# A change to a kernel

A Trainium2 kernel in raw Bass. Each change is traced through the code before it is run; then its result is given, and at the end why.

## The inputs

From the reference program:

~~~python
D_MODEL = 1024
BATCH = 1
SEQ = 256
DEPTH = 2
GRID_W = 64
CTX_LEN = 256
D_MIX = D_MODEL
HEAD_DIM = 64
ATT_W = D_MIX // 2
N_HEADS = ATT_W // HEAD_DIM
N_KV_HEADS = 2
GQA_GROUP = N_HEADS // N_KV_HEADS
KV_W = N_KV_HEADS * HEAD_DIM
CONV_W = D_MIX // 4
FOUR_W = D_MIX - ATT_W - CONV_W
FOUR_HEADS = 4
FOUR_HEAD_DIM = FOUR_W // FOUR_HEADS
CONV_K = 31
WINDOW = 128
BLOCK = 128
ROPE_BASE = 10000.0
EPS = 1e-6
NEG_INF = -1e30
SPLITS = (ATT_W, KV_W, KV_W, ATT_W, CONV_W, CONV_W, CONV_W, FOUR_W, FOUR_W)
IN_W = ATT_W + 2 * KV_W + ATT_W + 3 * CONV_W + 2 * FOUR_W
DEPTH_2 = 1
ROPE_THETA = 10000.0
RMS_EPS = 1e-6
Q_BLOCK = 128
A_HEADS = 8
A_KV_HEADS = 2
IDX_HEADS = 4
IDX_DIM = 64
TOPK_MAX = 256
B_PATTERNS = ((128, 1), (512, 4), (2048, 16))
B_N_GROUPS = 3
B_HEADS = 8
MEM_LEN = 256
M_HEADS = 4
M_HEAD_DIM = 128
BRANCH_WIDTH = 512
N_BRANCHES = 3
MOE_GROUPS = 4
EXPERTS_PER_GROUP = 4
N_EXPERTS = 16
MOE_TOPK = 2
EXPERT_HIDDEN = 512
IN_WIDTH = 6212
def setup_inputs(seed=0):
    out = dict(first_inputs(seed))
    for name, value in second_inputs(seed + 1).items():
        if name != "x":
            out[name + "_2"] = value
    return out
def setup_inputs(seed=0):
    import zlib
    import numpy as np
    out = dict(_drawn_inputs(seed))
    spreads = {}
    factors = {'attn_sink': 8.0,
     'conv_b': 3.333,
     'conv_ln_g': 4.75,
     'conv_ln_b': 3.989,
     'b_four': 4.503,
     'g_mem_2': 8.0,
     'b_gate_2': 2.725,
     'b_group_2': 29.84,
     'b_sub_2': 43.792,
     'g_final_2': 7.774,
     'g_ffn_2': 6.942}
    for name, (base, spread) in spreads.items():
        noise = np.random.default_rng([zlib.crc32(name.encode()), seed]).standard_normal(out[name].shape)
        drawn = base * np.exp(spread * noise) if base else spread * noise
        out[name] = jnp.asarray(drawn.astype(out[name].dtype))
    for name, factor in factors.items():
        out[name] = (out[name] * factor).astype(out[name].dtype)
    return out
~~~

## The kernel

This version passes the check below. Parts that the changes do not touch are left out, as marked.

~~~python
from contextlib import ExitStack
import numpy as np
import concourse.bass as bass
from concourse import mybir
ALU = mybir.AluOpType
ACT = mybir.ActivationFunctionType
AX = mybir.AxisListType
F32 = mybir.dt.float32
P = 128
D = 1024
KT = D // P
SEQ = 256
TT = SEQ // P
DEPTH = 2
# ... lines 15 to 22 left out
CB, CA, KK, VV, QQ, FU, GA, GC, GF = 0, 2, 4, 5, 6, 10, 12, 16, 18
# ... lines 24 to 32 left out
FIRST1 = [CB, CB + 1, CA, CA + 1, *ROPED1, GF, VV, FU, FU + 1, GF + 1]
TILES1 = [t for t in FIRST1 if t not in (VV, FU, FU + 1)]
GATES = IN1 - len(FIRST1)
FIRST_PAIRED = (4 + FIRST1.index(KK)) // 2
# ... lines 37 to 39 left out
LAG = {"l0": 2, "l1": 2, "abm": 2}
HELD = 6
# ... lines 42 to 72 stand in the diff
G_PART, G_READ, G_ADDED = V_PART + 7 * 3, V_READ + 5 * 3, V_ADDED + 3 * 3
G_WEIGHTS, G_TOKENS = V_WEIGHTS + 4 * 3, V_TOKENS + 4
# ... lines 75 to 77 left out
MIX_ORDER = (6, 7, 4, 5, 0, 1, 2, 3)
FIRST_IN2 = (4 + 14 + 4 * 8 + 6 + 2 * (KT + 2) + IN1) // 2
# ... lines 80 to 85 stand in the diff
UNIT = 2
SLOTS = 6
BASE = PADDED // UNIT
# ... lines 89 to 124 left out
N_C1 = _n
# ... lines 126 to 177 left out
def build(nc, w_stream, ada_in, x_in, mem_in, cols_in, wfour_in, wsmall_in, c0_in, c1_in, c2_in, slots_in, mv_kept, mem_kept, slots, rows, out):
    ctx = ExitStack()
    with ctx:
        def sb(name, shape):
            return ctx.enter_context(nc.sbuf_tensor(name, shape, F32))
        def sem(name):
            return ctx.enter_context(nc.semaphore(name))
        ring = sb("ring", [P, SLOTS, UNIT, KT * P])
        X = sb("X", [P, 2, KT, SEQ])
        H = sb("H", [P, 2, KT, SEQ])
        PR = sb("PR", [P, 2 * IN1, SEQ])
        UN = sb("UN", [P, 4352])
        Y = sb("Y", [P, 16, SEQ])
        NB = sb("NB", [P, 2048])
# ... lines 192 to 205 left out
        CW = sb("CW", [P, 4096])
# ... lines 207 to 228 left out
        P1 = PR.rearrange("p (t s) n -> p t s n", s=2)
# ... lines 230 to 247 left out
        E1 = PR.rearrange("p t n -> p (t n)")
        TK = E1[:, 0:2048].rearrange("p (t n) -> p t n", t=TT)
        TE = E1[:, 2048:3072].rearrange("p (k n) -> p k n", k=KT)
        SG = E1[:, 3072:3584]
        HT = c0[:, C0["ones_d"][0]:C0["tri"][1]].rearrange("p (k n) -> p k n", k=4)
        YS = E1[:, 4608:5632]
        SEL = E1[:, 5632:5888].rearrange("p (t n) -> p t n", t=TT)
        PX = E1[:, 5888:5888 + TT * EC].rearrange("p (t n) -> p t n", t=TT)
        MK1 = E1[:, 6032:6064].rearrange("p (t n) -> p t n", t=TT)
        CN = E1[:, 6064:6072]
        SW = X1[:, 0:256].rearrange("p (t n) -> p t n", t=TT)
        SWT = X1[:, 256:512]
        XT = H[:, 0, :, :].rearrange("p k n -> p (k n)").rearrange("p (t n) -> p t n", t=TT)
        YG = [Y.rearrange("p t n -> p (t n)")[:, q * D:(q + 1) * D] for q in range(4)]
        XG = YG[2].rearrange("p (t n) -> p t n", t=TT)
# ... lines 263 to 274 stand in the diff
        spare = [P1[:, t:t + 2, 1, :] for t in (0, 2, QQ, QQ + 2, FU, GA, GA + 2, GA + 4)]
        spare += [X1[:, QUARTER * q:QUARTER * (q + 1)].rearrange("p (a n) -> p a n", a=2) for q in range(4)]
        S_OUT += [spare[3 * n:3 * n + 3] for n in range(4)]
        V_T = [SP[:, 3072 * g:3072 * (g + 1)].rearrange("p (q k n) -> p q k n", q=3, k=4) for g in range(2)]
        V_T = [[x[:, q, :, :] for q in range(3)] for x in V_T]
        V_T.append([x.rearrange("p (k n) -> p k n", k=4) for x in (MORE[:, 0:1024], MORE[:, 1024:2048], X1[:, 1024:2048])])
        V_S = H[:, 1, :, :].rearrange("p k n -> p (k n)").rearrange("p (q k n) -> p q k n", q=4, k=4)
        G_S = [MORE[:, 512 * q:512 * (q + 1)] for q in range(4)] + [X1[:, 1024:1536], X1[:, 1536:2048]]
        G_S = [G_S[0:3], G_S[3:6]]
        M_S = [[E1[:, 512 * (3 * x + q):512 * (3 * x + q + 1)] for q in range(3)] for x in range(2)]
        G_T = NB.rearrange("p (q k n) -> p q k n", q=4, k=4)
# ... lines 286 to 303 left out
        sc = ctx.enter_context(nc.psum_tensor("sc", [P, 2, 1024], F32))
# ... lines 305 to 314 left out
        ada_landed = [sem(f"ada_landed{b}") for b in range(ADA_BLOCKS)]
# ... lines 316 to 334 left out
        lin_ready, lin_taken = sem("lin_ready"), sem("lin_taken")
# ... lines 336 to 338 left out
        fill_ready, fill_taken, gates_act, gated = (sem(n) for n in ("fill_ready", "fill_taken", "gates_act", "gated"))
# ... lines 340 to 343 left out
        roped, conv_done, conv_sq, conv_norm, conv_act, four_even, four_odd = (
            sem(n) for n in ("roped", "conv_done", "conv_sq", "conv_norm", "conv_act", "four_even", "four_odd"))
        weights_mixed, tokens_mixed, half_in = (sem(n) for n in ("weights_mixed", "tokens_mixed", "half_in"))
        quarter_made, quarter_read, quarter_added = (sem(n) for n in ("quarter_made", "quarter_read", "quarter_added"))
# ... lines 348 to 352 left out
        shifted = {n: sem(f"shifted_{n}") for n in ("l0", "l1")}
        four_ready, four_taken = sem("four_ready"), sem("four_taken")
# ... lines 355 to 375 left out
        def t1(name):
            return cb[:, slice(*C1[name])]
        def t2(name):
# ... lines 379 to 384 stand in the diff
        def out_half(x, p, s):
            return x[:, :, 0, s * P:(s + 1) * P] if p >= 4 else x[:, :, s, :]
# ... lines 387 to 391 left out
        def v_banks(g):
            return sc[:, g % 2, 0:SEQ], sc[:, g % 2, 512:512 + SEQ], aux[g % 2][:, 0:SEQ]
        def b_banks(c, x):
            a, b = 512 * (c % 2), 512 * ((c + 1) % 2)
            return sc[:, x, a:a + P], aux[x][:, 0:P], sc[:, x, b:b + P]
        def b_at(c, x, product):
            return B_PART + 14 * c + {1: 1, 2: 3, 6: 5, 5: 7, 7: 9, 3: 11, 4: 13}[product] + x
# ... lines 399 to 427 left out
        def item(q, ks, mask, vs, bank, scale, sink=None, to=None, qs=None):
# ... lines 429 to 483 left out
        turn = {}
        T_LAST = {}
        V_TURN = {}
        block = ctx.enter_context(nc.Block())
        @block.tensor
        def _(pe):
# ... lines 490 to 534 left out
            def unit_of_pair():
                u = at["block"] // UNIT
                at["block"] += UNIT
                at["owed"], at["open"] = at["owed"] + at["open"], 0
                pe.wait_ge(unit_in[u % SLOTS], 16 * (u // SLOTS + 1))
                return ring[:, u % SLOTS, :, :]
            def quarter(dst, left, right, start=True):
                for i in range(4):
                    part = left[:, i * P:(i + 1) * P] if len(left.shape) == 2 else left[:, i // 2, i % 2 * P:i % 2 * P + P]
                    m = mm(dst, part, right[:, i, :], start=start and i == 0, stop=i == 3, skip_group_check=True)
                    if i < 3:
                        frees(m)
                return m
            def paired_in(n):
                w, (s1, s2, s4) = unit_of_pair(), S_IN[n]
                lo, hi = LO_HI
                t1, t3, t2, t4 = T_IN
                alpha, beta, gamma = in_banks(n)
                if n < 2:
                    pe.wait_ge(open_taken, n + 1)
                    pe.wait_ge(aux_taken, at["aux"])
                    pe.wait_ge(fill_taken, ADA_BLOCKS)
                else:
                    pe.wait_ge(quarter_read, 5 * (n - 1))
                    pe.wait_ge(quarter_added, 3 * (n - 1))
                quarter(alpha, w[:, 0, lo], H[:, 0, 0:4, :]).then_inc(quarter_made, 1)
                quarter(beta, w[:, 0, hi], H[:, 0, 4:8, :]).then_inc(quarter_made, 1)
# ... lines 562 to 564 left out
                quarter(alpha, s2, t2, start=False).then_inc(quarter_made, 1)
                quarter(gamma, s1, t1).then_inc(quarter_made, 1)
                pe.wait_ge(quarter_read, 5 * n + 2)
                quarter(alpha, w[:, 1, lo], t3, start=False).then_inc(quarter_made, 1)
                pe.wait_ge(quarter_read, 5 * n + 3)
                pe.wait_ge(weights_mixed, 4 * n + 4)
                quarter(gamma, s4, H[:, 1, 4:8, :], start=False).then_inc(quarter_made, 1)
                pe.wait_ge(quarter_read, 5 * n + 4)
                pe.wait_ge(tokens_mixed, 4)
                quarter(alpha, w[:, 1, hi], t4, start=False).then_inc(quarter_made, 1)
                at["owed"] += 1
            def paired_out(first_p):
                couple = (first_p, first_p + 1)
                hi, lo = LO_HI
                layer = first_p // 4
                t1, t3, t2, t4 = T_OUT[layer]
                first, second = (out_half(YB, first_p, a) for a in range(2))
                w = {}
                for p in couple:
                    assert at["block"] // UNIT == FIRST_OUT[layer] + p % 4
                    w[p] = unit_of_pair()
                    if p % 4 >= 2:
                        pe.wait_ge(quarter_read, OUT_READ + out_at(p - 2, 4))
# ... lines 588 to 593 stand in the diff
                pe.wait_ge(gated, KT * layer + 4)
                for p in couple:
                    for i in (0, 1):
                        m = mm(out_banks(p)[0], w[p][:, 0, lo][:, i * P:(i + 1) * P], first[:, 4 + i, :], start=False, stop=i == 1,
                               skip_group_check=True)
                        if i == 0:
# ... lines 600 to 639 stand in the diff
                        if k0 == 0:
                            filling["w"] = block_of_weights()
                        for k in range(k0, k0 + PER_STEP[layer]):
                            m = mm(bank[:, 0:ns * SEQ], filling["w"][:, k, :], H[:, 0:ns, k, :],
# ... lines 644 to 646 left out
                    if k0 + PER_STEP[layer] == KT:
                        m.then_inc(fill_ready, 1)
                if layer == 0 and i in ADA_TURNS:
                    c = ADA_TURNS[i]
                    pe.wait_ge(fill_taken, ADA_BLOCKS + FILLS[0].index(("ada", c)) + 1)
                    ada_turned(c, SQ[:, c - 1, :])
            def mean_squares(*names):
# ... lines 654 to 656 left out
                for x, bank in enumerate(banks):
                    mm(bank[:, 0:SEQ], t0("ones_d"), SA[:, x * SEQ:(x + 1) * SEQ], start=True, stop=True).then_inc(lin_ready, 1)
# ... lines 659 to 688 left out
            def token_tiles(key, tiles, after_all=None):
                w = [unit_of_weights() for _ in range(2)]
                for n, (src, tt, width) in enumerate(tiles):
                    bank = lin_bank((*key, n))
                    last = after_all is None and n == len(tiles) - 1
# ... lines 694 to 700 left out
                    m.then_inc(lin_ready, 1)
# ... lines 702 to 893 left out
            def paired_values(g):
                lo, hi = (unit_of_weights() for _ in range(2))
                s1, s3, s2, s4 = (V_S[:, q, :, :] for q in range(4))
                t1, t2, t4 = V_T[g]
# ... lines 898 to 920 left out
            def paired_queries(c):
                lo, hi = LO_HI
                s1, s3, s2, s4 = (V_S[:, q, :, :] for q in range(4))
# ... lines 924 to 993 left out
            def paired_gates(c):
                lo, hi = LO_HI
                h11, h12 = H[:, 0, 0:4, 0:P], H[:, 0, 0:4, P:SEQ]
                h21, h22 = H[:, 0, 4:8, 0:P], H[:, 0, 4:8, P:SEQ]
                t1, t3, t2, t4 = (G_T[:, q, :, :] for q in range(4))
# ... lines 999 to 1067 left out
            def paired_merged():
                lo, hi = LO_HI
                h11, h12, h21, h22 = (H[:, 1, k:k + 4, a:a + P] for k in (0, 4) for a in (0, P))
                t1, t3, t2, t4 = (G_T[:, q, :, :] for q in range(4))
# ... lines 1072 to 1140 left out
            one, before = t0("tri")[:, P:2 * P], t0("tri")[:, 0:P]
# ... lines 1142 to 1323 left out
        def _(act):
# ... lines 1325 to 1332 left out
            def half_turned(bank):
                n = ropes[0]
                ropes[0] += 1
                if n >= 2:
                    act.wait_ge(roped, n - 1)
# ... lines 1338 to 1367 left out
            def attention(name, between):
# ... lines 1369 to 1371 left out
                for p in range(n_pairs + lag + 1):
                    between(2 * p)
                    for x in range(2):
# ... lines 1375 to 1382 left out
                        if p < n_pairs:
                            it, g = items[2 * p + x], first[name] + 2 * p + x
                            act.wait_ge(bias_ready, g + 1)
                            lo = 1
                            if it["sink"] is not None:
                                sinks += 1
                                act.wait_ge(sink_in, sinks)
                                lo = 0
                            n, buf = S_of(g)
                            e = buf[:, lo:1 + it["w"]]
# ... lines 1393 to 1395 left out
            def drain(n):
                return {2 * n + 1: MIX_ORDER[0:2], 2 * n + 3: MIX_ORDER[2:4], 2 * n + 5: MIX_ORDER[4:]}
# ... lines 1398 to 1403 stand in the diff
                    if what == "ada":
                        fn(SQ[:, x - 1, :], bank, ACT.Copy).then_inc(fill_taken, 1)
                    else:
                        ns = 2 - layer
                        fn(P1[:, GA + x, 0:ns, :], bank[:, 0:ns * SEQ], ACT.Copy).then_inc(fill_taken, 1)
# ... lines 1409 to 1416 left out
            fn(RV[:, 0, :], sc[:, 0, 0:TT], ACT.Sqrt, bias=col("eps")).then_inc(first_root, 1)
            fn(RT[:, 0, :], sc[:, 0, 256:512], ACT.Sqrt, bias=col("eps")).then_inc(mem_root, 1)
# ... lines 1419 to 1421 left out
            fn(RS[:, :], sc[:, 1, 0:512], ACT.Sqrt, bias=col("eps")).then_inc(first_root, 1)
            def ada_block(b):
                act.wait_ge(fill_ready, b + 1)
                fn(S1[:, b, 1:513], sc[:, b % 2, 512:1024], ACT.Copy).then_inc(fill_taken, 1)
# ... lines 1426 to 1429 left out
            for b in range(ADA_BLOCKS):
                act.wait_ge(mod_ready, b + 1)
                for k in (2 * b, 2 * b + 1):
                    act.wait_ge(normed["l0"], 2 * k + 2)
                    fn(H[:, 1, k, :], H[:, 1, k, :], ACT.Identity, bias=MOD[:, 0, k, 1:2], scale=GS[:, k, 1:2]).then_inc(shifted["l0"], 1)
# ... lines 1435 to 1444 left out
            def memory_again():
                act.dma_start(H[:, 1, :, :].rearrange("p k n -> p (k n)"), mem_kept).then_inc(keys_in, 16)
            def copied_keys(layer):
                for x in range(2):
                    act.wait_ge(keys_ready, 2 * layer + x + 1)
                    fn(PR[:, AT[MK + 2 * layer + x], :], sc[:, x, 0:SEQ], ACT.Copy).then_inc(keys_taken, 1)
            def paired_in(n):
# ... lines 1452 to 1454 left out
                fn(P1[:, t, 0, :], alpha, ACT.Copy).then_inc(quarter_read, 1)
                if n:
                    act.wait_ge(quarter_read, 5 * n)
                    half_turned(P1[:, PAIRED[n - 1][1], 0, :]).then_inc(half_in, 1)
                act.wait_ge(quarter_made, 7 * n + 3)
                fn(P1[:, t, 1, :], alpha, ACT.Copy).then_inc(quarter_read, 1)
                act.wait_ge(quarter_made, 7 * n + 4)
                if n >= 2:
                    act.wait_ge(quarter_added, 3 * (n - 2) + 2)
                fn(SA[:, n % 2 * SEQ:(n % 2 + 1) * SEQ], gamma, ACT.Copy).then_inc(quarter_read, 1)
                act.wait_ge(quarter_made, 7 * n + 5)
                fn(P1[:, u, 1, :], alpha, ACT.Copy).then_inc(quarter_read, 1)
                act.wait_ge(quarter_added, 3 * n + 1)
                half_turned(P1[:, t, 0, :]).then_inc(half_in, 1)
                act.wait_ge(quarter_made, 7 * n + 7)
                fn(P1[:, u, 0, :], alpha, ACT.Copy).then_inc(quarter_read, 1)
            for layer in range(DEPTH):
# ... lines 1472 to 1480 left out
                if layer == 1:
                    copied_keys(0)
                    for t in (CB, CB + 1):
                        take()
                        act.wait_ge(lin_taken, turn[L, t] + 1)
                        fn(P1[:, t, 0, :], P1[:, t, 0, :], ACT.Sigmoid).then_inc(glu_gates, 1)
                for t in TILES1[2:] if layer == 1 else TILES1:
# ... lines 1488 to 1505 left out
                    if layer == 0 and t == GF:
                        for l in range(DEPTH):
                            act.wait_ge(four_ready, l + 1)
                            fn(WF[:, l, 0, :, :].rearrange("p f n -> p (f n)"), sc[:, l, 512:1024], ACT.Copy).then_inc(four_taken, 1)
                            fn(WF[:, l, 1, :, :].rearrange("p f n -> p (f n)"), take()[:, :], ACT.Copy).then_inc(lin_taken, 1)
                    if layer == 0 and t in (CA, CA + 1):
                        act.wait_ge(open_ready, t - CA + 1)
                        fn(P1[:, t, 0:2, :], sc[:, t - CA, 0:512], ACT.Copy).then_inc(open_taken, 1)
# ... lines 1514 to 1519 left out
                    ins = fn(P1[:, t, 0:n, :], bank, ACT.Sigmoid if t < CA else ACT.Copy)
# ... lines 1521 to 1529 left out
                gate_steps = drain(len(STAGES[L]) // 2)
                def between(i):
# ... lines 1532 to 1542 stand in the diff
                                v_ = CV[:, t, 0:ns, :]
                                fn(v_, v_, ACT.Silu, bias=col(f"ln_b{layer}", t), scale=col(f"ln_g{layer}", t)).then_inc(conv_act, 1)
                        g = P1[:, GA + k, 0:ns, :]
# ... lines 1546 to 1551 left out
            for k in range(KT):
# ... lines 1553 to 1555 left out
                elif k == 0:
# ... lines 1557 to 1565 left out
            for t in range(IN2):
                if t == AV:
                    fn(SQ[:, 0, 0:SEQ], take()[:, 0:SEQ], ACT.Copy).then_inc(lin_taken, 1)
                elif BV <= t < BV + 12:
                    if t % 4 == 0:
# ... lines 1571 to 1578 left out
                        if g >= 2:
                            act.wait_ge(quarter_added, V_ADDED + 3 * (g - 2) + 2)
# ... lines 1581 to 1585 left out
                elif t in COUPLES:
# ... lines 1587 to 1590 left out
                    act.wait_ge(lin_taken, turn["in2", t - 1] + 1)
# ... lines 1592 to 1596 left out
                    for x in range(2):
                        act.wait_ge(quarter_made, b_at(c, x, 5))
                        if c:
                            act.wait_ge(quarter_added, b_added(c - 1, x, 5))
# ... lines 1601 to 1607 left out
                    for x in range(2):
                        act.wait_ge(quarter_added, b_added(c, x, 3))
# ... lines 1610 to 1735 left out
        def _(pool):
# ... lines 1737 to 1739 left out
            def mixed(n, u, lo, hi, to):
                w = ring[:, u % SLOTS, :, :]
                pool.wait_ge(unit_in[u % SLOTS], 16 * (u // SLOTS + 1))
                w11, w12, w21, w22 = w[:, 0, lo], w[:, 0, hi], w[:, 1, lo], w[:, 1, hi]
                if len(to[0].shape) == 3:
                    w11, w12, w21, w22 = (x.rearrange("p (a n) -> p a n", a=2) for x in (w11, w12, w21, w22))
                nc.gpsimd.tensor_tensor(to[0], w21, w22, ALU.add).then_inc(weights_mixed, 1)
                pool.wait_ge(weights_mixed, 4 * n + 1)
                nc.gpsimd.tensor_tensor(w21, w11, w21, ALU.subtract).then_inc(weights_mixed, 1)
                nc.gpsimd.tensor_tensor(to[1], to[0], w11, ALU.subtract).then_inc(weights_mixed, 1)
                pool.wait_ge(weights_mixed, 4 * n + 3)
                nc.gpsimd.tensor_tensor(to[2], w12, to[1], ALU.subtract).then_inc(weights_mixed, 1)
            for n in range(len(PAIRED)):
                pool.wait_ge(fill_ready, 3 if n == 0 else 4)
                if n == 0:
                    pool.wait_ge(normed["l0"], 4 * 3)
                    pool.wait_ge(shifted_x, 2 * 3)
# ... lines 1757 to 1776 stand in the diff
            pool.wait_ge(tokens_in, 16)
            pool.wait_ge(rows_in, 1)
# ... lines 1779 to 1799 left out
        def _(dve):
            v = nc.vector
            at = {"aux": 0, "step": 0, "sq": 0}
            def step(ins):
                at["step"] += 1
                ins.then_inc(dve_step, 1)
                return at["step"]
            def after(n):
                dve.wait_ge(dve_step, n)
# ... lines 1809 to 1826 left out
            def norm_both(layer):
                L = f"l{layer}"
                for streams in NORM_ORDER[layer]:
                    dve.wait_ge(lin_taken, turn[f"norm{streams[-1]}"] + 1)
# ... lines 1831 to 1881 left out
            def attention(name, between=lambda i: None):
# ... lines 1883 to 1895 left out
                def read(p):
                    for i in (2 * p, 2 * p + 1):
                        it, s, g = items[i], scored_first[name] + i, first[name] + i
                        if i >= HELD or g >= HELD and name != "abm":
                            dve.wait_ge(lin_ready, T_LAST[g - HELD] + 1)
# ... lines 1901 to 1923 left out
            for layer in range(DEPTH):
# ... lines 1925 to 1927 left out
                if layer == 0:
# ... lines 1929 to 1938 left out
                    for b in range(ADA_BLOCKS):
                        after(n_inverse)
                        for k in (2 * b, 2 * b + 1):
                            for s in range(2):
                                v.tensor_tensor(H[:, s, k, :], X[:, s, k, :], RI[:, s * SEQ:(s + 1) * SEQ], ALU.mult).then_inc(normed[L], 1)
                        modulation_of(b)
                        dve.wait_ge(normed[L], 4 * (b + 1))
                        for k in (2 * b, 2 * b + 1):
                            v.tensor_scalar(H[:, 0, k, :], H[:, 0, k, :], GS[:, k, 0:1], MOD[:, 0, k, 0:1],
                                            ALU.mult, ALU.add).then_inc(shifted_x, 1)
                        if b == 0:
                            dve.wait_ge(mem_root, 1)
                            inverted = step(v.reciprocal(RT[:, 1, :], RT[:, 0, :]))
                            dve.wait_ge(lin_ready, TT)
                            after(inverted)
                            for k in range(KT):
                                v.tensor_tensor(MG[:, k, :], MG[:, k, :], RT[:, 1, :], ALU.mult).then_inc(mem_normed, 1)
                    dve.wait_ge(shifted["l0"], KT)
                    dve.wait_ge(shifted_x, KT)
                    v.tensor_tensor(T_IN[0], H[:, 1, 0:4, :], H[:, 0, 0:4, :], ALU.subtract).then_inc(tokens_mixed, 1)
# ... lines 1959 to 1966 stand in the diff
                if layer == 0:
                    dve.wait_ge(open_taken, 2)
                else:
                    for t in (CB, CB + 1):
                        dve.wait_ge(lin_ready, turn[L, t] + 1)
                        v.tensor_copy(P1[:, t, 0, :], lin[turn[L, t] % 2][:, 0:SEQ]).then_inc(lin_taken, 1)
                    dve.wait_ge(glu_gates, 2)
                    dve.wait_ge(lin_taken, turn[L, CA + 1] + 1)
                dve.wait_ge(pads_ready, 1)
# ... lines 1976 to 1981 stand in the diff
                        k, t = taps.pop(0)
                        after(last[t])
# ... lines 1984 to 1989 left out
                        if taps:
                            last[t] = step(ins)
# ... lines 1992 to 1996 left out
                if layer == 0:
                    for q, (t, u) in enumerate(PAIRED):
# ... lines 1999 to 2004 left out
                        v.tensor_tensor(P1[:, t, 0, :], P1[:, t, 0, :], beta, ALU.add).then_inc(quarter_added, 1)
# ... lines 2006 to 2009 left out
                        v.tensor_tensor(P1[:, u, 1, :], P1[:, u, 1, :], SA[:, q % 2 * SEQ:(q % 2 + 1) * SEQ], ALU.add).then_inc(quarter_added, 1)
                        dve.wait_ge(quarter_made, 7 * q + 6)
                        v.tensor_tensor(P1[:, t, 1, :], P1[:, t, 1, :], gamma, ALU.add).then_inc(quarter_added, 1)
# ... lines 2013 to 2036 left out
                def conv_normed():
                    dve.wait_ge(lin_taken, turn[L, "var"] + 1)
                    after(step(v.reciprocal(RI[:, 0:n], RS[:, 0:n])))
# ... lines 2040 to 2046 stand in the diff
                        modulation(ADA_TURNS[2 * p - 1])
                    n_pairs = len(STAGES[L]) // 2
# ... lines 2049 to 2054 left out
                def gate_by(n_gate):
                    k = MIX_ORDER[n_gate]
                    dve.wait_ge(gates_act, KT * layer + n_gate + 1)
                    if k in (4, 5):
# ... lines 2059 to 2069 stand in the diff
                dve.wait_ge(tokens_mixed, tokens + 1)
                v.tensor_tensor(t2_, second_tokens[:, 0:4, :], t1_, ALU.subtract).then_inc(tokens_mixed, 1)
                v.tensor_tensor(t3_, second_tokens[:, 0:4, :], second_tokens[:, 4:8, :], ALU.subtract).then_inc(tokens_mixed, 1)
                dve.wait_ge(tokens_mixed, tokens + 2)
                v.tensor_tensor(t4_, first_tokens[:, 0:4, :], t2_, ALU.subtract).then_inc(tokens_mixed, 1)
                def joined(p, product, bank, s, t, before=None):
                    dve.wait_ge(quarter_made, OUT_PART + out_at(p, product))
                    if before:
                        dve.wait_ge(quarter_read, OUT_READ + out_at(p, before))
# ... lines 2079 to 2105 left out
                dve.wait_ge(quarter_read, OUT_READ + out_at(base + 3, 4))
            dve.wait_ge(aux_taken, at["aux"])
            for name, c, dst, gain in (("mix", slice(0, SEQ), H[:, 0], GG[:, 2, :]),
                                       ("fin1", slice(SEQ, 512), X[:, 0], col("final_g", 0, KT))):
                dve.wait_ge(lin_taken, turn[name] + 1)
# ... lines 2111 to 2115 left out
            def mixed_queries(c, x):
# ... lines 2117 to 2119 left out
                v.tensor_tensor(t1, w[:, 1, lo], w[:, 0, lo], ALU.subtract).then_inc(weights_mixed, 1)
                v.tensor_tensor(w[:, 1, lo], w[:, 1, hi], w[:, 1, lo], ALU.subtract).then_inc(weights_mixed, 1)
                dve.wait_ge(weights_mixed, n + 1)
                v.tensor_tensor(t2, w[:, 1, hi], t1, ALU.subtract).then_inc(weights_mixed, 1)
                dve.wait_ge(weights_mixed, n + 3)
                v.tensor_tensor(t4, w[:, 0, hi], t2, ALU.subtract).then_inc(weights_mixed, 1)
            for t in range(IN2):
# ... lines 2127 to 2162 left out
                    v.tensor_copy(AVT[:, :, :], take(("turn", ("in2", AV)))[:, 0:SEQ].rearrange("p (t n) -> p t n", t=TT)).then_inc(aux_taken, 1)
                if t == IQ:
                    def mixed_values(g):
                        lo, hi = (ring[:, u % SLOTS, :, :].rearrange("p b (k n) -> p (b k) n", n=512) for u in (FIRST_V + 2 * g, FIRST_V + 2 * g + 1))
                        for u in (FIRST_V + 2 * g, FIRST_V + 2 * g + 1):
                            dve.wait_ge(unit_in[u % SLOTS], 16 * (u // SLOTS + 1))
                        t1, t2, t4 = V_T[g]
# ... lines 2170 to 2177 left out
                    s1, s3, s2, s4 = (V_S[:, q, :, :] for q in range(4))
# ... lines 2179 to 2419 left out
            link(v.tensor_tensor(RF["both"], RF["first"], RF["second"], ALU.add))
            v.tensor_tensor(by_group(MK1), by_group(RF["both"]), over_group(RF["group"]), ALU.mult).then_inc(places_from, 1)
# ... lines 2422 to 2438 left out
            link(v.tensor_reduce(RF["sum"], RF["e"][:, :, 0:4], AX.X, ALU.add))
            link(v.scalar_tensor_tensor(out=RF["sum"], in0=e2, scalar=1.0, in1=RF["sum"], op0=ALU.add, op1=ALU.mult))
# ... lines 2441 to 2444 left out
            link(v.tensor_tensor(RF["both"], RF["weight1"], RF["weight2"], ALU.add))
            link(v.tensor_tensor(by_group(CM), by_group(RF["both"]), over_group(RF["group"]), ALU.mult))
# ... lines 2447 to 2490 left out
            def added(half):
# ... lines 2492 to 2555 left out
def kernel(**inputs):
# ... lines 2557 to 2568 left out
    nothing = np.full(HD - len(iw), a["w_in_2"].shape[2])
    in2 = np.concatenate([aq[grouped], ak, iq, ik, iw, nothing, bq, bk, mq[:3 * P], av, bv, mq[3 * P:]])
    def units(*blocks):
        b = np.concatenate(blocks)
        return b.reshape(len(b) // UNIT, UNIT, P, KT * P).transpose(0, 2, 1, 3).reshape(-1, P, UNIT * KT * P)
    order1 = FIRST1 + list(range(GA, GF))
    tok1 = np.concatenate([in1[P * t:P * t + P] for t in (VV, FU, FU + 1, GF + 1)])
    n = len(FIRST1)
    w_in_0, w_in_1 = (tiles_of(a["w_in"][l][:, in1], IN1)[order1] for l in range(DEPTH))
    for l, w in ((0, w_in_0), (1, w_in_1)):
# ... lines 2579 to 2583 left out
    w_mem[4:] = wide_of(a["w_mem_kv_2"][0][:, 512:])
    ada = [ada_of(a["w_ada"], c) for c in range(1, ADA_CHUNKS)]
# ... lines 2586 to 2592 stand in the diff
    gates = tiles_of(a["w_gate_2"][0], ADA)
    branches = [pairs_of(a["w_branch_2"][0, b][grouped] if b == 0 else a["w_branch_2"][0, b]) for b in range(3)]
# ... lines 2595 to 2605 left out
    w_stream = np.concatenate(head + [units(*stream), *tail]).reshape(N_UNITS, P, UNIT, KT * P)
# ... lines 2607 to 2650 left out
~~~

## The check

Each version is built for the chip and then run in the instruction-level simulator with its race detector on. The run must end, and the outputs must be finite and agree with the reference within bounds. A version can fail by a data race, a semaphore race, a deadlock, NaN or inf, wrong values, a read of memory that it has not written, or a refusal by the build. The simulator fills memory that was never written with NaN and refuses most reads of bytes that still belong to an earlier tile.

## Change 1, to the kernel above

~~~diff
--- before.py
+++ after.py
@@ -42,31 +42,30 @@
 TURNED = 6
 ADA_BLOCKS = 4
 ADA_CHUNKS = DEPTH * 6 // ADA_BLOCKS
-FILLS = ([("gate", 0), ("gate", 1), ("ada", 1), ("gate", 2), ("gate", 3), ("ada", 2), ("gate", 4), ("gate", 5)],
-         [("gate", t) for t in range(GATES)])
-SEQUENCE = (("gate", 0, 0, 4), ("ada", 1, 0, 2), ("gate", 1, 0, 4), ("ada", 1, 2, 2), ("gate", 2, 0, 4), ("ada", 2, 0, 2),
-            ("gate", 3, 0, 4), ("ada", 2, 2, 2), ("gate", 4, 0, 4), ("gate", 5, 0, 4))
+FILLS = ([("ada", 1), ("ada", 2)], [("gate", t) for t in range(GATES)])
+GATE_PAIRS = GATES // 2
+SEQUENCE = (("gate", 0, 0, 7), ("ada", 1, 0, 4), ("gate", 1, 0, 7), ("ada", 2, 0, 4), ("gate", 2, 0, 7))
 GATES_FROM = ADA_BLOCKS + sum(len(f) for f in FILLS)
-PIECES = ([(what, x, 2 * q) for what, x, a, n in SEQUENCE for q in range(a, a + n)],
+PIECES = ([(what, x, q if what == "gate" else 2 * q) for what, x, a, n in SEQUENCE for q in range(a, a + n)],
           [("gate", t, 4 * q) for t in range(GATES) for q in range(2)])
-FILL_STEPS = ([*PIECES[0][:30], None, *PIECES[0][30:]],
+FILL_STEPS = ([*PIECES[0][:11], None, *PIECES[0][11:14], None, *PIECES[0][14:26], None, PIECES[0][26], None, *PIECES[0][27:]],
               [*PIECES[1][:10], None, None, PIECES[1][10], None, None, None, PIECES[1][11]])
 ADA_TURNS = {13: 1, 25: 2}
 def fill_of(layer, what, x):
     n = ADA_BLOCKS + len(FILLS[0]) * layer + FILLS[layer].index((what, x))
     if layer:
         return n, n % 2, n - 1
-    bank = 1 if what == "ada" or x == GATES - 1 else 0
-    before = [fill_of(0, *f)[0] for f in FILLS[0][:n - ADA_BLOCKS] if (f[0] == "ada") == bank]
-    return n, bank, before[-1] + 1 if before else ADA_BLOCKS - 1 + bank
+    return n, 1, n
 NORM_ORDER = (((0, 1),), ((0,), (1,)))
 PAIRED = ((KK, QQ), (QQ + 1, QQ + 2), (QQ + 3, GF))
 QUARTER = 4 * P
 LO_HI = (slice(0, QUARTER), slice(QUARTER, 2 * QUARTER))
 FINAL = (0, 2, 1, 3, 4, 6, 5, 7)
-OUT_PART, B_PART = 7 * 3, 7 * 11
+F_PART, F_ADDED, F_MIX, F_TOKENS = 7 * 3, 3 * 3, 3, 4
+OUT_PART, B_PART = F_PART + 7 * GATE_PAIRS, F_PART + 7 * GATE_PAIRS + 7 * 8
+OUT_MIX, OUT_TOKENS = F_MIX + GATE_PAIRS, F_TOKENS + 2
 OUT_READ, B_READ = 5 * 3, 5 * 3 + 7 * 8
-B_ADDED, B_WEIGHTS, V_TOKENS = 3 * 3, 4 * 11, 4 * 3
+B_ADDED, B_WEIGHTS, V_TOKENS = F_ADDED + 7 * GATE_PAIRS, 4 * (OUT_MIX + 8), OUT_TOKENS + 4 * 2
 COUPLES = (BQ + 8, BK + 2, BK + 8)
 V_PART, V_READ = B_PART + 14 * len(COUPLES), B_READ + 10 * len(COUPLES)
 V_ADDED, V_WEIGHTS = B_ADDED + 6 * len(COUPLES), B_WEIGHTS + 8 * len(COUPLES)
@@ -80,6 +79,8 @@
 N_HEAD_BLOCKS = DEPTH * (ADA + IN1 + KT) - 4 * ADA_BLOCKS + IN2 + 8 + ADA + 12 + KT
 FIRST_OUT = (4 + len(FIRST1) + sum(n if what == "gate" else 4 * n for what, _, _, n in SEQUENCE if what == "ada") + GATES) // 2
 FIRST_OUT = (FIRST_OUT, FIRST_OUT + (KT + 2 + IN1) // 2)
+FILL_UNIT = [(4 + len(FIRST1)) // 2 + sum(1 if f[0] == "gate" else 2 * f[3] for f in SEQUENCE[:SEQUENCE.index(("gate", x, 0, 7))])
+             for x in range(GATE_PAIRS)]
 FIRST_GATE = (4 + 14 + 4 * 8 + 6 + 2 * (KT + 2) + IN1 + IN2 + EARLY + 1) // 2
 FIRST_V = (4 + 14 + 4 * 8 + 6 + 2 * (KT + 2) + IN1 + BV) // 2
 PADDED = N_HEAD_BLOCKS + N_HEAD_BLOCKS % 2
@@ -263,12 +264,14 @@
         S_IN = [[E1[:, a + QUARTER * q:a + QUARTER * (q + 1)] for q in range(3)] for a in (6144, 7680)]
         S_IN.append([E1[:, 512 * t:512 * (t + 1)] for t in (VV, FU, FU + 1)])
         H0 = H[:, 0, :, :].rearrange("p k n -> p (k n)")
-        spare = [E1[:, QUARTER * q:QUARTER * (q + 1)] for q in (0, 1, 2, 3, FU, FU + 1)]
+        spare = [E1[:, QUARTER * q:QUARTER * (q + 1)] for q in (FU, FU + 1)] + [NB[:, QUARTER * q:QUARTER * (q + 1)] for q in range(4)]
         spare += [H0[:, QUARTER * q:QUARTER * (q + 1)] for q in range(4)]
         spare += [CW[:, N_C1 + QUARTER * q:N_C1 + QUARTER * (q + 1)] for q in range(2)]
         S_OUT = [spare[3 * n:3 * n + 3] for n in range(4)]
         T_IN = Y.rearrange("p t n -> p (t n)").rearrange("p (q k n) -> p q k n", q=4, k=4)
-        T_IN = [T_IN[:, q, :, :] for q in range(4)]
+        T_IN = [*(T_IN[:, q, :, :] for q in range(3)), E1[:, 1024:2048].rearrange("p (k n) -> p k n", k=4)]
+        T_FILL = [E1[:, 0:1024].rearrange("p (k n) -> p k n", k=4), H[:, 1, 0:4, :], T_IN[2], T_IN[3]]
+        S_FILL = [E1[:, QUARTER * VV:QUARTER * (VV + 1)], *(CW[:, N_C1 + QUARTER * q:N_C1 + QUARTER * (q + 1)] for q in range(2))]
         T_OUT = SP[:, 4 * 772:].rearrange("p (q k n) -> p q k n", q=3, k=4)
         T_OUT = [FT, *(T_OUT[:, q, :, :] for q in range(3))]
         T_OUT = [T_OUT, [YB[:, k:k + 4, 1, a:a + P] for k in (0, 4) for a in (0, P)]]
@@ -379,6 +382,8 @@
             return cb[:, slice(*C2[name])]
         def in_banks(n):
             return sc[:, n % 2, 0:SEQ], aux[n % 2][:, 0:SEQ], sc[:, (n + 1) % 2, 512:512 + SEQ]
+        def fill_bank(q):
+            return sc[:, q % 2, 512:512 + SEQ]
         def out_banks(p):
             n = P if p >= 4 else SEQ
             return lin[p % 2][:, 0:n], sc[:, p % 2, 0:n], sc[:, p % 2, 512:512 + n]
@@ -588,6 +593,8 @@
                     else:
                         pe.wait_ge(gated, KT * layer + 2)
                         pe.wait_ge(fill_taken, ADA_BLOCKS + len(FILLS[0]) + layer * len(FILLS[1]))
+                        if layer == 0:
+                            pe.wait_ge(quarter_added, F_ADDED + 7 * GATE_PAIRS)
                     for i in (2, 3):
                         frees(mm(out_banks(p)[0], w[p][:, 0, lo][:, i * P:(i + 1) * P], first[:, 4 + i, :], start=i == 2, stop=False,
                                  skip_group_check=True))
@@ -600,40 +607,78 @@
                             frees(m)
                     m.then_inc(quarter_made, 1)
                 for p in couple:
-                    pe.wait_ge(tokens_mixed, 4 * layer + 5)
-                    pe.wait_ge(weights_mixed, 4 * (len(PAIRED) + p) + 1)
+                    pe.wait_ge(tokens_mixed, OUT_TOKENS + 4 * layer + 1)
+                    pe.wait_ge(weights_mixed, 4 * (OUT_MIX + p) + 1)
                     quarter(out_banks(p)[2], S_OUT[p][0], t1).then_inc(quarter_made, 1)
                 pe.wait_ge(gated, KT * layer + KT)
                 for p in couple:
                     quarter(out_banks(p)[1], w[p][:, 0, hi], first[:, 0:4, :]).then_inc(quarter_made, 1)
                 for p in couple:
                     pe.wait_ge(quarter_read, OUT_READ + out_at(p, 1))
-                    pe.wait_ge(weights_mixed, 4 * (len(PAIRED) + p) + 3)
-                    pe.wait_ge(tokens_mixed, 4 * layer + 7)
+                    pe.wait_ge(weights_mixed, 4 * (OUT_MIX + p) + 3)
+                    pe.wait_ge(tokens_mixed, OUT_TOKENS + 4 * layer + 3)
                     quarter(out_banks(p)[0], S_OUT[p][1], t2, start=False).then_inc(quarter_made, 1)
                 for p in couple:
                     pe.wait_ge(quarter_read, OUT_READ + out_at(p, 6))
                     quarter(out_banks(p)[0], w[p][:, 1, lo], t3, start=False).then_inc(quarter_made, 1)
                 for p in couple:
                     pe.wait_ge(quarter_read, OUT_READ + out_at(p, 5))
-                    pe.wait_ge(weights_mixed, 4 * (len(PAIRED) + p) + 4)
+                    pe.wait_ge(weights_mixed, 4 * (OUT_MIX + p) + 4)
                     quarter(out_banks(p)[2], S_OUT[p][2], second[:, 0:4, :], start=False).then_inc(quarter_made, 1)
                 for p in couple:
                     pe.wait_ge(quarter_read, OUT_READ + out_at(p, 7))
-                    pe.wait_ge(tokens_mixed, 4 * layer + 8)
+                    pe.wait_ge(tokens_mixed, OUT_TOKENS + 4 * layer + 4)
                     quarter(out_banks(p)[0], w[p][:, 1, hi], t4, start=False).then_inc(quarter_made, 1)
                 at["owed"] += 2
             filling = {}
+            def gate_quarter(x, q):
+                n, (lo, hi), (s1, s2, s4), (t1, t3, t2, t4) = 7 * x + q, LO_HI, S_FILL, T_FILL
+                if q == 0:
+                    assert at["block"] // UNIT == FILL_UNIT[x]
+                    filling["w"] = unit_of_pair()
+                w = filling["w"]
+                if n == 0:
+                    pe.wait_ge(four_taken, 2)
+                if q == 0:
+                    pe.wait_ge(quarter_added, F_ADDED + n)
+                if q == 1 and x:
+                    pe.wait_ge(fill_taken, ADA_BLOCKS + x)
+                if q >= 2:
+                    pe.wait_ge(quarter_added, F_ADDED + n - 1)
+                if q == 0:
+                    m = quarter(fill_bank(q), w[:, 0, lo], H[:, 0, 0:4, :])
+                if q == 1:
+                    m = quarter(fill_bank(q), w[:, 0, hi], H[:, 0, 4:8, :])
+                if q == 2:
+                    pe.wait_ge(weights_mixed, 4 * (F_MIX + x) + 1)
+                    pe.wait_ge(tokens_mixed, F_TOKENS + 1)
+                    m = quarter(fill_bank(q), s1, t1)
+                if q == 3:
+                    pe.wait_ge(weights_mixed, 4 * (F_MIX + x) + 3)
+                    m = quarter(fill_bank(q), s2, t2)
+                if q == 4:
+                    pe.wait_ge(tokens_mixed, F_TOKENS + 2)
+                    m = quarter(fill_bank(q), w[:, 1, lo], t3)
+                if q == 5:
+                    pe.wait_ge(weights_mixed, 4 * (F_MIX + x) + 4)
+                    m = quarter(fill_bank(q), s4, H[:, 1, 4:8, :])
+                if q == 6:
+                    m = quarter(fill_bank(q), w[:, 1, hi], t4)
+                    at["owed"] += 1
+                m.then_inc(quarter_made, 1)
             def fill(layer, i):
                 ns = 2 - layer
-                if i < len(FILL_STEPS[layer]) and FILL_STEPS[layer][i]:
-                    what, x, k0 = FILL_STEPS[layer][i]
+                step = FILL_STEPS[layer][i] if i < len(FILL_STEPS[layer]) else None
+                if layer == 0 and step and step[0] == "gate":
+                    gate_quarter(*step[1:])
+                elif step:
+                    what, x, k0 = step
                     n, b, taken = fill_of(layer, what, x)
                     bank = sc[:, b, 512:1024]
                     if k0 == 0:
                         pe.wait_ge(fill_taken, taken)
-                        if n in (ADA_BLOCKS, ADA_BLOCKS + 2):
-                            pe.wait_ge(four_taken, b + 1)
+                        if layer == 0:
+                            pe.wait_ge(quarter_added, F_ADDED + 7 * x - 1)
                     if what == "ada":
                         m = ada_step(bank, k0)
                     else:
@@ -1398,6 +1443,8 @@
             def fill(layer, i):
                 if i < len(FILL_STEPS[layer]) and FILL_STEPS[layer][i] and FILL_STEPS[layer][i][2] + PER_STEP[layer] == KT:
                     what, x, _ = FILL_STEPS[layer][i]
+                    if layer == 0 and what == "gate":
+                        return
                     n, b, _ = fill_of(layer, what, x)
                     act.wait_ge(fill_ready, n + 1)
                     bank = sc[:, b, 512:1024]
@@ -1532,11 +1579,12 @@
                     if i == 2 * (len(STAGES[L]) // 2) - 1:
                         warm_up(ACT.Silu)
                     fill(layer, i)
-                    if layer == 0 and i == len(FILL_STEPS[0]) - 1:
-                        memory_again()
                     if i == 2 * (len(STAGES[L]) // 2):
                         act.wait_ge(fill_taken, ADA_BLOCKS + len(FILLS[0]) + layer * len(FILLS[1]))
                     for k in gate_steps.get(i, ()):
+                        if k == 4 and layer == 0:
+                            act.wait_ge(quarter_added, F_ADDED + 7 * GATE_PAIRS)
+                            memory_again()
                         if k == 4:
                             act.wait_ge(conv_norm, layer + 1)
                             for t in range(2):
@@ -1757,20 +1805,36 @@
                 else:
                     pool.wait_ge(tokens_mixed, 4)
                 mixed(n, FIRST_PAIRED + n, *LO_HI, S_IN[n])
+            pool.wait_ge(tokens_mixed, F_TOKENS)
+            nc.gpsimd.tensor_copy(T_FILL[0], T_IN[0]).then_inc(tokens_mixed, 1)
+            pool.wait_ge(quarter_made, F_PART)
+            pool.wait_ge(four_ready, 2)
+            mixed(F_MIX, FILL_UNIT[0], *LO_HI, S_FILL)
+            pool.wait_ge(lin_ready, turn["l0", GF + 1] + 1)
+            pool.wait_ge(tokens_mixed, F_TOKENS + 1)
+            nc.gpsimd.tensor_copy(T_FILL[1], T_IN[1]).then_inc(tokens_mixed, 1)
             pool.wait_ge(sinks_ready, 1)
+            mixed_before = {14: 1, 28: 2}
             for name in ("l0", "l1"):
                 for i, it in enumerate(STAGES[name]):
                     g = first[name] + i
+                    if g in mixed_before:
+                        x = mixed_before[g]
+                        pool.wait_ge(quarter_made, F_PART + 7 * x - 1)
+                        mixed(F_MIX + x, FILL_UNIT[x], *LO_HI, S_FILL)
                     if g >= HELD:
                         pool.wait_ge(probs_ready, g - HELD + 1)
                     nc.gpsimd.tensor_copy(S_of(g)[1][:, 0:1], SK[:, it["sink"]:it["sink"] + 1]).then_inc(sink_in, 1)
                 layer = int(name == "l1")
                 if layer:
                     pool.wait_ge(normed["l1"], 2 * KT)
+                else:
+                    pool.wait_ge(conv_norm, 1)
+                    pool.wait_ge(roped, 5)
                 for n in range(4):
                     if n == 2:
-                        pool.wait_ge(tokens_mixed, 4 * layer + 8)
-                    mixed(len(PAIRED) + 4 * layer + n, FIRST_OUT[layer] + n, *LO_HI[::-1], S_OUT[4 * layer + n])
+                        pool.wait_ge(tokens_mixed, OUT_TOKENS + 4 * layer + 4)
+                    mixed(OUT_MIX + 4 * layer + n, FIRST_OUT[layer] + n, *LO_HI[::-1], S_OUT[4 * layer + n])
             nc.gpsimd.memset(MARK[:, 1:2], 0.0).then_inc(marked, 1)
             pool.wait_ge(marked, 1)
             pool.wait_ge(table_cleared, 16)
@@ -1959,8 +2023,6 @@
                     dve.wait_ge(tokens_mixed, 1)
                     v.tensor_tensor(T_IN[1], H[:, 1, 4:8, :], H[:, 1, 0:4, :], ALU.subtract).then_inc(tokens_mixed, 1)
                     v.tensor_tensor(T_IN[2], H[:, 1, 4:8, :], T_IN[0], ALU.subtract).then_inc(tokens_mixed, 1)
-                    dve.wait_ge(tokens_mixed, 3)
-                    v.tensor_tensor(T_IN[3], H[:, 0, 4:8, :], T_IN[2], ALU.subtract).then_inc(tokens_mixed, 1)
                 else:
                     gains(1)
                     norm_both(1)
@@ -1976,6 +2038,10 @@
                 last = {}
                 for t in range(2):
                     last[t] = step(v.tensor_tensor(U[:, t, 0:ns, PAD:PAD + SEQ], P1[:, CA + t, 0:ns, :], P1[:, CB + t, 0:ns, :], ALU.mult))
+                if layer == 0:
+                    after(last[1])
+                    dve.wait_ge(tokens_mixed, 3)
+                    v.tensor_tensor(T_IN[3], H[:, 0, 4:8, :], T_IN[2], ALU.subtract).then_inc(tokens_mixed, 1)
                 taps = [(k, t) for k in range(CONV_K) for t in range(2)]
                 def conv(n_taps):
                     for _ in range(min(n_taps, len(taps))):
@@ -2040,7 +2106,35 @@
                     for t in range(2):
                         ins = v.tensor_tensor(CV[:, t, 0:ns, :], CV[:, t, 0:ns, :], RI[:, 0:n].rearrange("p (s n) -> p s n", s=ns), ALU.mult)
                     ins.then_inc(conv_norm, 1)
+                def gate_quarter(x, q):
+                    n, added = 7 * x + q, F_ADDED + 7 * x
+                    bank, (c11, c12), (c21, c22) = fill_bank(q), *([P1[:, GA + 2 * x + f, s, :] for s in range(2)] for f in range(2))
+                    dve.wait_ge(quarter_made, F_PART + n + 1)
+                    if q == 0:
+                        v.tensor_copy(c12, bank).then_inc(quarter_added, 1)
+                    if q == 1:
+                        dve.wait_ge(quarter_added, added + 1)
+                        v.tensor_tensor(c11, c12, bank, ALU.add).then_inc(quarter_added, 1)
+                    if q == 2:
+                        v.tensor_copy(c22, bank).then_inc(quarter_added, 1)
+                    if q == 3:
+                        v.tensor_tensor(c12, c12, bank, ALU.add).then_inc(quarter_added, 1)
+                    if q == 4:
+                        dve.wait_ge(quarter_added, added + 4)
+                        v.tensor_tensor(c21, c12, bank, ALU.add).then_inc(quarter_added, 1)
+                        step(v.tensor_tensor(c12, c12, c22, ALU.add))
+                        dve.wait_ge(quarter_added, added + 5)
+                        joined_at[0] = step(v.tensor_tensor(c22, c22, c21, ALU.add))
+                    if q == 5:
+                        after(joined_at[0])
+                        v.tensor_tensor(c12, c12, bank, ALU.add).then_inc(quarter_added, 1)
+                    if q == 6:
+                        v.tensor_tensor(c21, c21, bank, ALU.add).then_inc(quarter_added, 1)
+                joined_at = [0]
                 def between(p):
+                    for i in (2 * p, 2 * p + 1):
+                        if layer == 0 and i < len(FILL_STEPS[0]) and FILL_STEPS[0][i] and FILL_STEPS[0][i][0] == "gate":
+                            gate_quarter(*FILL_STEPS[0][i][1:])
                     if p == 2:
                         conv_normed()
                     if layer == 0 and 2 * p - 1 in ADA_TURNS:
@@ -2059,11 +2153,13 @@
                         dve.wait_ge(conv_act, 2 * layer + k - 3)
                     branch = CV[:, k - 4, 0:ns, :] if k in (4, 5) else YB[:, k, 0:ns, :]
                     v.tensor_tensor(YB[:, k, 0:ns, :], branch, P1[:, GA + k, 0:ns, :], ALU.mult).then_inc(gated, 1)
+                if layer == 0:
+                    dve.wait_ge(tokens_mixed, F_TOKENS + 2)
                 attention(L, between)
                 dve.wait_ge(aux_taken, at["aux"])
                 for n_gate in range(4, KT):
                     gate_by(n_gate)
-                base, tokens = 4 * layer, 4 * layer + 4
+                base, tokens = 4 * layer, OUT_TOKENS + 4 * layer
                 first_tokens, second_tokens = (out_half(YB, base, a) for a in range(2))
                 t1_, t3_, t2_, t4_ = T_OUT[layer]
                 dve.wait_ge(gated, KT * layer + KT)
@@ -2586,7 +2682,7 @@
     first = [np.concatenate([a["w_ada"][0][:, m * D + 256 * b:m * D + 256 * b + 256] for m in range(2)], 1) for b in range(ADA_BLOCKS)]
     ada_in = np.stack(first).reshape(2 * ADA_BLOCKS, 4, P, 512).transpose(0, 2, 1, 3).reshape(2 * ADA_BLOCKS, P, 2048)
     n = len(FIRST1)
-    filled = [w_in_0[n + x:n + x + 1] if what == "gate" else ada[x - 1][4 * a:4 * (a + steps)] for what, x, a, steps in SEQUENCE]
+    filled = [w_in_0[n + 2 * x:n + 2 * x + 2] if what == "gate" else ada[x - 1][4 * a:4 * (a + steps)] for what, x, a, steps in SEQUENCE]
     head = [units(w_mem[4:], w_in_0[:n], *filled)]
     stream = [tiles_of(a["w_out"][0][of_heads], KT), w_mem[0:2], w_in_1, tiles_of(a["w_out"][1][of_heads], KT),
               w_mem[2:4], w_in_2]
~~~

### Trace

1. The diff in order.
   - Constants: `FILLS[0]` keeps the two ada chunks. `SEQUENCE` gives 7+4+7+4+7 = 29 pieces. `fill_of(0, …)` always gives bank 1. New bases are `F_PART`, `F_ADDED`, `F_MIX`, `F_TOKENS`, `OUT_MIX`, `OUT_TOKENS` and `FILL_UNIT`.
   - Buffers: `spare` (S_OUT) moves to FU, FU+1 and NB. `T_IN[3]` moves to E1[1024:2048]. `T_FILL` and `S_FILL` are new, as is `fill_bank` in `sc[:, q % 2, 512:768]`.
   - PE: one wait in `paired_out`, renumbered waits, `gate_quarter`, and a new `fill`.
   - ACT: `fill` skips gates, and `memory_again` comes later.
   - Pool: two token copies, three `mixed` calls, waits before S_OUT.
   - DVE: `T_IN[3]` after U, `gate_quarter`, a `tokens_mixed` wait.
   - Host: gate tiles are packed in pairs.

2. Stream positions. FIRST1 has 14 entries and GATES is 6, so GATE_PAIRS is 3. `FILL_UNIT[0]` = 18//2 = 9. `FILL_UNIT[1]` = 9+1+8 = 18. `FILL_UNIT[2]` = 9+1+8+1+8 = 27. FIRST_OUT[0] = (4+14+32+6)/2 = 28, which is the unit after 27. The host emits 2, 16, 2, 16, 2 blocks, so every gate pair begins on a unit boundary and the assert on `at["block"]` holds.

3. Step table. Pieces 0–10 sit at i=0–10, 11–13 at 12–14, 14–25 at 16–27, 26 at 29, and 27–28 at 31–32. Length is 33, as before. Ada 1 ends at i=10 and `ADA_TURNS` reads it at 13 with fill_taken 5. Ada 2 ends at i=23 and is read at 25 with 6. Could ACT drain a gate piece by mistake? q=6 meets the `+ PER_STEP == KT` test, but `what == "gate"` returns before `fill_of`. In layer 1, n starts at 6 instead of 12, so its parity is unchanged.

4. Counters. quarter_made gains 21, so OUT_PART = 42 and B_PART = 98. quarter_added gets one increment for each q, 7 per pair, so B_ADDED = 30. quarter_read gains none. weights_mixed gains 12: OUT_MIX = 6 and B_WEIGHTS = 56. tokens_mixed gains the two Pool copies: OUT_TOKENS = 6 and V_TOKENS = 14. Increments 5 and 6 come only from Pool after its wait for 4, and DVE passes a wait for 6 before adding the next, so no two sources can meet one wait.

5. Algebra. `mixed` makes S1 = w21+w22, S3 = w11−w21 in place, S2 = S1−w11, S4 = w12−S2. Tokens are T1, T3, T2 and T4 = H0hi−T2. DVE: c12 = P1; c11 = P1+P2; c22 = S1T1; c12 += S2T2; c21 = c12+S3T3; c12 += c22; c22 += c21; c12 += S4·H1hi; c21 += w22·T4. For c21 this gives w11H0lo + S2T2 + S3T3 + w22(H0hi−T2), which reduces to w21H0lo + w22H0hi. The other three outputs also match the 2×2 product.

6. DVE read-after-write. The Trainium skill's VectorE page says the drain does not make this safe. q=1 waits `added + 1`, q=4 waits `added + 4`, the c22 sum waits `added + 5`, and q=5 uses `after(joined_at[0])`. q=3 reads c12 from q=0, already awaited at q=1. q=6 reads c21, awaited at q=4. Every dependent read has a wait in front. ACT's later read of c22 is covered too, since q=5 cannot increment before the joined step is complete.

7. PSUM. `fill_bank` alternates two 2 KiB banks. For q≥2, PE waits F_ADDED+n−1, which is the drain of product n−2 in the same bank. Middle case, x=1: ada 1 at i=7 waits quarter_added 9+6 = 15, the drain of x=0's q=5 in bank 1. Then x=1's q=0 waits 16 and q=1 waits fill_taken 5. First trip: quarter_added 9 covers the last gamma and `four_taken` 2 covers the WF copies. Last: `paired_out` waits 30. No PE write meets a DVE or ACT read in one bank.

8. `T_IN[3]` goes over the CA tiles. `after(last[1])` follows both U products, which read them. Does that create a cycle? U needs `open_taken` 2, which needs PE's open tiles; those lie before FIRST_PAIRED. `paired_in(0)` waits for tokens_mixed 4 only before its last product. The producer of `pads_ready` is left out. Nothing printed closes a loop.

9. `T_FILL[0]` goes over the CB tiles. Pool waits tokens_mixed 4, hence after U. `T_FILL[1]` goes over H[:,1,0:4]. Its last plain readers are the layer 0 projections, and Pool waits lin_ready for GF+1, the last entry of FIRST1. TILES1 keeps GF+1, so a turn under that key is consistent with ACT's drain, though the defining line is left out. DVE's wait for 6 before `attention` keeps Y[0:2048] until both copies are complete. T_IN[2] lies in YB tiles 4 and 5, written by `gate_by` only after ACT has passed quarter_added 30.

10. `S_FILL`. VV was S_IN[2], read by PE up to quarter_made 21, which Pool awaits. The CW pieces wait for four_ready 2. Whether a matmul into the `take()` bank still reads that area after four_ready is left out. For x=1 Pool waits 21+6 = 27, after q=5 has read s4; for x=2 it waits 34. q=6 reads only w22 and t4.

11. Pool against PE. At g=14 the mix needs quarter_made 27 (i=5) and unit 18 in slot 0, freed by unit 12 near i=8. PE first needs it at i=14, and Pool's prior wait is only probs_ready 8 for g=13. At g=28: quarter_made 34 (i=18), and unit 27 in slot 3, freed by unit 21 near i=21. PE needs it at i=26, and the prior wait is probs_ready 22. Item 21 is well behind i=26. The dependency points backwards both times.

12. DVE against PE. `between(p)` waits for products at 2p and 2p+1, and PE needs only the drain of the product two earlier, taken by then. The last one, i=32, falls at p=16, before ACT's step 35 waits for 30. The exact place of `between` in DVE's `attention` is left out.

13. S_OUT. FU and FU+1 are free after quarter_made 21. NB is written after conv_norm 1 and roped 5; its users are left out. S_OUT[2] and [3] wait for OUT_TOKENS+4, which follows all gating and so quarter_added 30; H0 and CW are then idle. `memory_again` overwrites H[:,1] after quarter_added 30, past the last T3 and H1hi reads.

14. Legality. Pool's new operands are all SBUF, each DVE op has one PSUM input, and each matmul writes 256 fp32 columns inside one bank. The unit is owed only after q=6, so the ring slot is not released while w22 is in use.

15. Weighing. No printed line gives a fault. The riskiest new accesses are S_FILL over CW and S_OUT over NB. They are closed by `pool.wait_ge(four_ready, 2)` and by the `conv_norm` and `roped` waits, as far as the printed lines go. The counts, units, banks and algebra all close, so the forecast is that it passes, with a hidden alias race as the main alternative.

Verdict before the run: it passes the check (chance of passing: 75 in 100).

### Result

The version passed the check. It also gave the right result on a Trainium2 chip.

## Why change 1 passed

A near version failed with a data race:

~~~text
PsumBankConflict: PSUM bank conflict (core 0): DVE READ(sc) and the earlier PE WRITE(sc) both use PSUM bank 5, partitions 0-31, and nothing orders them: the earlier instruction is PE instruction #276 and engine DVE is only synchronized with PE instructions through #272.
Prior Instruction I-487 :  PE Matmult out=[dt.float32@sc_set+768:[[2048, 128], [1, 256]]] in=[dt.float32@H_set+1792:[[4096, 128], [1, 256]], dt.float32@ring_set+2944:[[12288, 128], [1, 128]]] start_tensor_calc=False stop_tensor_calc=True tile_size=(128, 128) tile_position=(0, 0)  update:S[quarter_made]++1
[cut]
~~~

From that version to this one (the hunks that bear on the fault; 2 others are left out):

~~~diff
--- before.py
+++ after.py
@@ -45,5 +45,5 @@
 FILLS = ([("ada", 1), ("ada", 2)], [("gate", t) for t in range(GATES)])
 GATE_PAIRS = GATES // 2
-SEQUENCE = (("ada", 1, 0, 2), ("gate", 0, 0, 7), ("ada", 1, 2, 2), ("gate", 1, 0, 7), ("ada", 2, 0, 4), ("gate", 2, 0, 7))
+SEQUENCE = (("gate", 0, 0, 7), ("ada", 1, 0, 4), ("gate", 1, 0, 7), ("ada", 2, 0, 4), ("gate", 2, 0, 7))
 GATES_FROM = ADA_BLOCKS + sum(len(f) for f in FILLS)
 PIECES = ([(what, x, q if what == "gate" else 2 * q) for what, x, a, n in SEQUENCE for q in range(a, a + n)],
@@ -383,6 +383,6 @@
         def in_banks(n):
             return sc[:, n % 2, 0:SEQ], aux[n % 2][:, 0:SEQ], sc[:, (n + 1) % 2, 512:512 + SEQ]
-        def fill_bank(n):
-            return sc[:, 0, 512 + n % 2 * SEQ:512 + (n % 2 + 1) * SEQ]
+        def fill_bank(q):
+            return sc[:, q % 2, 512:512 + SEQ]
         def out_banks(p):
             n = P if p >= 4 else SEQ
@@ -639,27 +639,30 @@
                 w = filling["w"]
                 if n == 0:
-                    pe.wait_ge(four_taken, 1)
-                    pe.wait_ge(quarter_added, F_ADDED)
-                if n >= 2:
+                    pe.wait_ge(four_taken, 2)
+                if q == 0:
+                    pe.wait_ge(quarter_added, F_ADDED + n)
+                if q == 1 and x:
+                    pe.wait_ge(fill_taken, ADA_BLOCKS + x)
+                if q >= 2:
                     pe.wait_ge(quarter_added, F_ADDED + n - 1)
                 if q == 0:
-                    m = quarter(fill_bank(n), w[:, 0, lo], H[:, 0, 0:4, :])
+                    m = quarter(fill_bank(q), w[:, 0, lo], H[:, 0, 0:4, :])
                 if q == 1:
-                    m = quarter(fill_bank(n), w[:, 0, hi], H[:, 0, 4:8, :])
+                    m = quarter(fill_bank(q), w[:, 0, hi], H[:, 0, 4:8, :])
                 if q == 2:
                     pe.wait_ge(weights_mixed, 4 * (F_MIX + x) + 1)
                     pe.wait_ge(tokens_mixed, F_TOKENS + 1)
-                    m = quarter(fill_bank(n), s1, t1)
+                    m = quarter(fill_bank(q), s1, t1)
                 if q == 3:
                     pe.wait_ge(weights_mixed, 4 * (F_MIX + x) + 3)
-                    m = quarter(fill_bank(n), s2, t2)
+                    m = quarter(fill_bank(q), s2, t2)
                 if q == 4:
                     pe.wait_ge(tokens_mixed, F_TOKENS + 2)
-                    m = quarter(fill_bank(n), w[:, 1, lo], t3)
+                    m = quarter(fill_bank(q), w[:, 1, lo], t3)
                 if q == 5:
                     pe.wait_ge(weights_mixed, 4 * (F_MIX + x) + 4)
-                    m = quarter(fill_bank(n), s4, H[:, 1, 4:8, :])
+                    m = quarter(fill_bank(q), s4, H[:, 1, 4:8, :])
                 if q == 6:
-                    m = quarter(fill_bank(n), w[:, 1, hi], t4)
+                    m = quarter(fill_bank(q), w[:, 1, hi], t4)
                     at["owed"] += 1
                 m.then_inc(quarter_made, 1)
@@ -675,6 +678,6 @@
                     if k0 == 0:
                         pe.wait_ge(fill_taken, taken)
-                        if n == ADA_BLOCKS:
-                            pe.wait_ge(four_taken, 2)
+                        if layer == 0:
+                            pe.wait_ge(quarter_added, F_ADDED + 7 * x - 1)
                     if what == "ada":
                         m = ada_step(bank, k0)
@@ -2104,5 +2109,5 @@
                 def gate_quarter(x, q):
                     n, added = 7 * x + q, F_ADDED + 7 * x
-                    bank, (c11, c12), (c21, c22) = fill_bank(n), *([P1[:, GA + 2 * x + f, s, :] for s in range(2)] for f in range(2))
+                    bank, (c11, c12), (c21, c22) = fill_bank(q), *([P1[:, GA + 2 * x + f, s, :] for s in range(2)] for f in range(2))
                     dve.wait_ge(quarter_made, F_PART + n + 1)
                     if q == 0:
~~~

The likeliest place to break is a PE product landing in the PSUM bank that DVE is draining. A 256-column fp32 product fills half a bank. The near version's `fill_bank(n)` kept both halves in `sc[:, 0, 512:1024]`, and its only wait on DVE's drain between gate products, `F_ADDED + n - 1` for n >= 2, lets product n start while product n-1 is still unread.

The message fits the first pair. `sc_set+768` is the upper half, `H_set+1792` is `H[:, 0, 7, :]`, and `ring_set+2944` is slot 1, `w[:, 0, hi]`, last part. That unit is 13 in the near order, so the write is x=0, q=1. DVE is synchronized through #272, four matmuls earlier, so the read is likely product 0's `v.tensor_copy(c12, bank)`.

Here `return sc[:, q % 2, 512:512 + SEQ]` puts neighbours in two banks. With that, `F_ADDED + n - 1` covers the last use of the same bank. q=6 and the next q=0 share bank 0, so q=0 waits `F_ADDED + n`. Ada chunks use `sc[:, 1, 512:1024]` whole, a bank that the odd products now share: they wait `F_ADDED + 7 * x - 1`, the next q=1 waits `fill_taken`, and ada 1 is no longer split around a gate pair.

The deciding rule, a conflict by bank and partitions rather than by address, is in the message and in the Trainium skill's PSUM page.

The trace in hindsight. The forecast was right. Step 7 decided it: alternating banks, the two-earlier drain, and the waits 15, 16, 5 and 30 all recount. Two steps are too broad, without effect on the forecast. Step 12 says that PE needs only the drain of the product two earlier, but q=0 of x=1 and x=2 waits `F_ADDED + n`, the drain of the product directly before it; the ada steps between them leave room for that drain. Step 14 gives each DVE op one PSUM input, but the two `step` sums at q=4 have none; at most one is what holds. The pass closes in the simulator, for this run, the left-out parts of steps 8 (`pads_ready`), 10 (readers of CW after `four_ready`), 12 (place of `between`) and 13 (users of NB). GATES = 6 in step 2 and the `GF + 1` turn in step 9 also rest on lines left out. The chip's right result agrees, but does not prove the absence of a race.

To carry over. When small products share PSUM slots, check that each write waits for the last reader of the whole bank, not of its own columns, also at the wrap between groups and where another user takes the bank.
